# A change to a kernel

A Trainium2 kernel in Tile for eight cores. Each change is traced through the code before it is run; then its result is given, and at the end why.

## The inputs

From the reference program:

~~~python
D_MODEL = 1024
BATCH = 1
SEQ = 512
DEPTH = 2
N_EVEN = (DEPTH + 1) // 2
N_ODD = DEPTH // 2
GRID_W = 64
CONV_DIM = 512
CONV_WIDTH = 31
SSM_DIM = 512
SSM_GROUP = 16
SSM_GROUPS = SSM_DIM // SSM_GROUP
SSM_STATE = 64
MIX_DIM = CONV_DIM + SSM_DIM
AB_IN_DIM = 2 * CONV_DIM + SSM_DIM
NA_HEADS = 16
NA_HEAD_DIM = D_MODEL // NA_HEADS
NA_WIN_ROWS = 8
NA_WIN_COLS = 16
FFN_DIM = -(-(8 * D_MODEL) // (3 * 256)) * 256
NORM_EPS = 1e-6
LN_EPS = 1e-5
MASK_VALUE = -1e30
kernel_name = 'hybrid_conv_s5_natten_encoder'
~~~

The reference program's inputs, by name, type and shape, before any split over the cores:

~~~text
x: bfloat16 [1, 512, 1024]
mix_norm: bfloat16 [2, 1024]
ffn_norm: bfloat16 [2, 1024]
ffn_w_gate: bfloat16 [2, 1024, 2816]
ffn_w_up: bfloat16 [2, 1024, 2816]
ffn_w_down: bfloat16 [2, 2816, 1024]
ab_w_in: bfloat16 [1, 1024, 1536]
conv_w: bfloat16 [1, 31, 512]
conv_b: bfloat16 [1, 512]
conv_ln_g: bfloat16 [1, 512]
conv_ln_b: bfloat16 [1, 512]
ssm_lambda_re: bfloat16 [1, 2, 32, 64]
ssm_lambda_im: bfloat16 [1, 2, 32, 64]
ssm_log_step: bfloat16 [1, 2, 32]
ssm_b_re: bfloat16 [1, 2, 32, 64, 16]
ssm_b_im: bfloat16 [1, 2, 32, 64, 16]
ssm_c_re: bfloat16 [1, 2, 32, 16, 64]
ssm_c_im: bfloat16 [1, 2, 32, 16, 64]
ssm_d: bfloat16 [1, 512]
ssm_glu_w: bfloat16 [1, 512, 512]
ssm_glu_b: bfloat16 [1, 512]
ab_w_out: bfloat16 [1, 1024, 1024]
na_w_qkv: bfloat16 [1, 1024, 3072]
na_q_norm: bfloat16 [1, 64]
na_k_norm: bfloat16 [1, 64]
na_rpb: bfloat16 [1, 16, 15, 31]
na_w_out: bfloat16 [1, 1024, 1024]
~~~

## The kernel

This version passes the check below. Parts that the changes do not touch are left out, as marked.

~~~python
import ml_dtypes
import numpy as np
import concourse.bass as bass
import concourse.tile as tile
from concourse import mybir
BF = mybir.dt.bfloat16
HF = mybir.dt.float16
F32 = mybir.dt.float32
ACT = mybir.ActivationFunctionType
ALU = mybir.AluOpType
AX = mybir.AxisListType
GROUPS = [list(range(8))]
ALL = ("core_a", "core_b", "hbm")
NA, NR = 36, 64
C_M8, C_I8, C_ROT = 8 * NA, 8 * NA + 8, 8 * NA + 16
C_TH = C_ROT + 16 * NR
PADW = 80
MAGIC = 12582912.0
def input_shard_spec():
    return {
        "ffn_w_gate": (None, None, ALL),
        "ffn_w_up": (None, None, ALL),
        "ffn_w_down": (None, ALL, None),
        "conv_w": (None, None, ALL),
        "conv_b": (None, ALL),
        "ssm_lambda_re": (None, None, ALL, None),
        "ssm_lambda_im": (None, None, ALL, None),
        "ssm_log_step": (None, None, ALL),
        "ssm_b_re": (None, None, ALL, None, None),
        "ssm_b_im": (None, None, ALL, None, None),
        "ssm_c_re": (None, None, ALL, None, None),
        "ssm_c_im": (None, None, ALL, None, None),
        "ssm_d": (None, ALL),
        "na_rpb": (None, ALL, None, None),
    }
def _consts():
    ci = np.zeros((128, 192), np.float32)
    ci[:, 64:192] = np.eye(128)
    ci[np.arange(128), np.arange(128) % 64] = 1.0
    cb = np.zeros((128, 640 + 128), np.float32)
    q = np.arange(128)
    c16 = (q // 64) * 8 + q % 8
    def m(cols_q, kc):
        st = np.clip(cols_q - 8, 0, 48)
        ok = (kc[None, :] >= st[:, None]) & (kc[None, :] < st[:, None] + 16)
        return np.where(ok, 0.0, -1e30)
    def order(lo, n):
        return np.concatenate([np.tile(lo + 8 * i + np.arange(8), 8) for i in range(n // 8)])
    cb[:, 0:192] = m(c16, np.concatenate([order(0, 8), order(8, 16)]))
    cb[:, 192:448] = m(16 + c16, np.concatenate([order(8, 16), order(24, 16)]))
    cb[:, 448:640] = m(48 + c16, np.concatenate([order(40, 16), order(56, 8)]))
    pp = (7 - (q % 64) // 8) * 16 + 15 - c16
    cb[pp, 640 + q] = 1.0
    cb[pp, 0:640] = cb[q, 0:640].copy()
    ce = np.zeros((10, C_TH + 256), np.float32)
    e = ce[0:8, 0:8 * NA].reshape(8, 8, NA)
    rot = ce[:, C_ROT:C_TH].reshape(10, 2, 8, NR)
    for gd in range(8):
        bwd = gd >= 4
        pc, pe, k = np.arange(9), np.arange(8), np.arange(NR)
        e[gd, gd, 0:9] = e[gd, gd, 9:18] = (8 - pc) if bwd else pc
        e[gd, gd, 18:26] = e[gd, gd, 26:34] = pe if bwd else 7 - pe
        e[gd, gd, 34:36] = 1
        rot[gd, :, gd] = (NR - 1 - k) if bwd else k
        ce[gd, C_M8 + gd] = 8
        ce[gd, C_I8 + gd] = 1
    for h in range(2):
        o = ce[8 + h, 0:8 * NA].reshape(8, NA)
        o[:, 0:9] = 0.25 + h / 4
        o[:, 9:18] = 0.5 + h / 4
        o[:, 18:26] = 0.25 - h / 4
        o[:, 26:34] = 0.5 - h / 4
        o[:, 34] = 0.25
        rot[8 + h, 0] = 0.25
        ce[8 + h, C_TH:].reshape(2, 128)[:, 64 * h:64 * h + 64] = 1.0
    return ci, cb, ce
def kernel(tc, ins, outs):
    nc = tc.nc
    V, S, P, T = nc.vector, nc.scalar, nc.gpsimd, nc.tensor
    dma = nc.sync.dma_start
    ci_np, cb_np, ce_np = _consts()
    ce_d = nc.inline_tensor(ce_np, name="cec")
    ci_d = nc.inline_tensor(ci_np.astype(ml_dtypes.bfloat16), name="cic")
    cb_d = nc.inline_tensor(cb_np.astype(ml_dtypes.bfloat16), name="cbc")
    import contextlib
    with contextlib.ExitStack() as stack:
# ... lines 87 to 89 left out
        def tl(shape, dt, name, tag=None, bufs=None):
            if tag is None:
                return cur[0].tile(list(shape), dt, name=name)
            return (cur[0] if tag in ("part0", "part1", "rc0", "rc1", "act", "th", "ph", "rnd", "outaT", "outbT") else sb).tile(list(shape), dt, name=name, tag=tag, bufs=bufs)
        def ps(shape=(128, 512), dt=F32, name="pb"):
            return psp.tile(list(shape), dt, name=name, tag="bank")
        def mm(out, lhsT, rhs, start, stop):
            return T.matmul(out, lhsT, rhs, start=start, stop=stop)
        pid = nc.sync.partition_id()
        ENG = mybir.EngineType
        gate_info = mybir.DependencyInfo(mybir.DependencyClass.Sync, mybir.DependencyReason.DATA)
        def gated(inst, after):
            tc.add_manual_dep(inst.ins, after.ins.name, gate_info, reason="gate")
        ci = tl((128, 192), BF, "ci")
        cb = tl((128, 768), BF, "cb")
        VT = tl((128, 96), F32, "VT")
        ones = tl((128, 128), BF, "ones")
        identh = tl((128, 128), HF, "identh")
        bones = tl((128, 128), BF, "bones")
        eps = tl((128, 3), F32, "eps")
        bn = tl((128, 2, 8, 32), BF, "bn")
        wqkv = tl((128, 8, 3, 128), BF, "wqkv")
        wno = tl((128, 8, 1024), BF, "wno")
        wg = [tl((128, 8, 352), BF, f"wg{l}") for l in range(2)]
        wu = [tl((128, 8, 352), BF, f"wu{l}") for l in range(2)]
        wd = [tl((128, 3, 1024), BF, f"wd{l}") for l in range(2)]
        ident, id64 = ci[:, 64:192], ci[:, 0:64]
        x0 = tl((128, 8, 64), F32, "x0", tag="xres", bufs=3)
        def load_ffn(l, after=None):
            g, u, d = wg[l], wu[l], wd[l]
            def put(o, i):
                inst = dma(o, i)
                if after is not None:
                    gated(inst, after)
            for t_, nm in ((g, "ffn_w_gate"), (u, "ffn_w_up")):
                for q in range(2):
                    put(t_[:, 4 * q:4 * q + 4], ins[nm][l].rearrange("(k p) n -> p k n", p=128)[:, 4 * q:4 * q + 4])
            put(d[:, 0:2], ins["ffn_w_down"][l, 0:256].rearrange("(k p) n -> p k n", p=128))
            put(d[0:96, 2], ins["ffn_w_down"][l, 256:352])
        LNEXP, SILU = "natural_log_exp_and_others", "silu_and_others"
        chain = {"act": None}
        def table(name):
            if chain["act"] is None:
                return S.preload_act_table_set(name)
            with tc.issue_after(chain["act"].ins):
                return S.preload_act_table_set(name)
        def rms_gather(xT, gcol, nm, kmajor=False):
# ... lines 137 to 139 left out
            for q in hs:
                S.activation(sq[:, q], xT[:, q], ACT.Square)
                V.tensor_tensor(xg[:, q], xT[:, q],
                                VT[:, gcol + q.start:gcol + q.stop].unsqueeze(2).to_broadcast([128, 4, 64]), ALU.mult)
            pss = ps((128, 64))
            for k in range(8):
                mm(pss[:], ones[:], sq[:, k, :], k == 0, k == 7)
            warm(8)
            rs = tl((128, 64), F32, "rs" + nm, tag="rs", bufs=1)
            pre = table(LNEXP)
            with tc.issue_after(pre.ins):
                S.activation(rs[:], pss[:], ACT.Ln, bias=eps[:, 0:1], scale=1.0 / 1024)
            chain["act"] = S.activation(rs[:], rs[:], ACT.Exp, scale=-0.5)
            hT = [tl((128, 4, 64), HF, f"hT{i}{nm}", tag=f"hT{i}", bufs=1) for i in range(2)]
            hA = [tl((128, 4, 8, 64) if kmajor else (128, 8, 4, 64), HF, f"hA{i}{nm}", tag=f"hA{i}", bufs=2) for i in range(2)]
            pat = "R p k t -> S p k R t" if kmajor else "R p k t -> S p R k t"
            for i, q in enumerate(hs):
                chain["hT"] = V.tensor_tensor(hT[i][:], xg[:, q], rs[:].unsqueeze(1).to_broadcast([128, 4, 64]), ALU.mult)
            with tc.collective(replica_groups=GROUPS, shared_outs=[t[:] for t in hA], sems=2) as cc:
                for i in range(2):
                    cc.remote_dma_broadcast_einops(hA[i][:], hT[i][:], remote_sem=cc.sems[i], repeat=pat)
                for i in range(2):
                    cc.wait_inc(cc.sems[i], 16, acquire=[hA[i][:]])
            if kmajor:
                return lambda k: hA[k // 4][:, k % 4]
            return lambda k: hA[k // 4][:, :, k % 4, :]
        def a2a2(outs_, ins_, pattern):
            with tc.collective(replica_groups=GROUPS, shared_outs=[t[:] for t in outs_], sems=2) as cc:
                for i in range(2):
                    cc.remote_dma_broadcast_einops(outs_[i][:], ins_[i][:], remote_sem=cc.sems[i], rearrange=pattern)
                for i in range(2):
                    cc.wait_inc(cc.sems[i], 16, acquire=[outs_[i][:]])
        def warm(n):
            junk = ps((128, 512))
            for _ in range(n):
                mm(junk[:], ident, wsrc[0], True, True)
        def a2a(out, in_, pattern):
            with tc.collective(replica_groups=GROUPS, shared_outs=[out], sems=1) as cc:
                (recv,) = cc.sems
                cc.remote_dma_broadcast_einops(out, in_, remote_sem=recv, rearrange=pattern)
                cc.wait_inc(recv, 16, acquire=[out])
# ... lines 181 to 191 left out
        lst = tl((8, 1), BF, "lst")
        lraw = tl((8, 2, 64), BF, "lraw")
        ce = tl((10, C_TH + 256), F32, "ce")
        craw = tl((128, 2, 64), BF, "craw")
        braw = tl((64, 2, 8, 16), BF, "braw")
        win = tl((128, 8, 5, 64), BF, "win")
        adma(lst[:], ins["ssm_log_step"][0].rearrange("d g -> (d g)").unsqueeze(1))
        adma(lraw[:, 0, :], ins["ssm_lambda_re"][0].rearrange("d g n -> (d g) n"))
        adma(lraw[:, 1, :], ins["ssm_lambda_im"][0].rearrange("d g n -> (d g) n"))
        adma(ci[:], ci_d[:, :])
        adma(ce[:], ce_d[:, :])
        S.preload_act_table_set(LNEXP)
        pdma = nc.gpsimd.dma_start
# ... lines 205 to 214 left out
        for i, nm in enumerate(("ssm_b_re", "ssm_b_im")):
            dma(braw[:, i], ins[nm][0].rearrange("d g n c -> n (d g) c"))
        dma(vec2[0:15, :], ins["conv_w"][0, 0:30].rearrange("(m two) c -> m (two c)", two=2))
        dma(vec2[15:16, 0:64], ins["conv_w"][0, 30:31])
        dma(vec2[32:40, 0:64], ins["conv_ln_g"][0].rearrange("(r c) -> r c", c=64))
# ... lines 220 to 229 left out
        SG = tl((64, 4, 240), BF, "SG")
        P.memset(SG[:], 0.0)
        JJ = tl((128, 8, 112), BF, "JJ")
        P.memset(JJ[:], 0.0)
        apad = tl((128, 544), HF, "apad")
        P.memset(apad[:], 0.0)
        V.memset(ones[:], 1.0)
        wz = sb.tile([128, 512], BF, name="wz")
        V.memset(wz[:], 0.0)
        wsrc = [wz[:]]
        V.memset(eps[:, 0:1], 1e-6)
        V.memset(eps[:, 1:2], 1e-5)
        V.memset(eps[:, 2:3], MAGIC)
        V.memset(bones[:], 0.0)
        V.memset(bones[0:64, 0:64], 1.0)
        V.memset(bones[64:128, 64:128], 1.0)
        PR = tl((8, 3, 128), F32, "PR")
        t8 = tl((8, 2, 128), F32, "t8")
        dup = lambda a: a.unsqueeze(1).to_broadcast([8, 2, 64])
        two = lambda a: a.rearrange("p (h n) -> p h n", h=2)
        th1, th8 = ce[0:8, C_TH:C_TH + 128], ce[0:8, C_TH + 128:C_TH + 256]
        dt8 = tl((8, 1), F32, "dt8")
        S.activation(dt8[:], lst[:], ACT.Exp)
        V.tensor_scalar(two(t8[:, 0]), dup(lraw[:, 1, :]), dt8[:], 0.15915494309189535, ALU.mult, ALU.mult)
        V.tensor_scalar(t8[:, 1], t8[:, 0], MAGIC, MAGIC, ALU.add, ALU.subtract)
        V.tensor_tensor(th1, t8[:, 0], t8[:, 1], ALU.subtract)
        V.tensor_scalar(two(PR[:, 0]), dup(lraw[:, 0, :]), dt8[:], None, ALU.mult)
        V.tensor_scalar(t8[:, 0], th1, 8.0, None, ALU.mult)
        V.tensor_scalar(t8[:, 1], t8[:, 0], MAGIC, MAGIC, ALU.add, ALU.subtract)
        V.tensor_tensor(th8, t8[:, 0], t8[:, 1], ALU.subtract)
        for i in range(2):
            V.tensor_copy(two(PR[:, 1 + i]), dup(lraw[:, i, :]))
        pt = ps((128, 96), BF)
        T.transpose(pt[:, 0:16], vec1[:], ci[0:16, 64:80])
        V.tensor_copy(VT[:, 0:16], pt[:, 0:16])
        px = ps((128, 8, 64), BF)
        for k in range(8):
            T.transpose(px[:, k, :], xs[:, 128 * k:128 * k + 128], ci[0:64, 64:128])
        sq0 = tl((128, 8, 64), BF, "sq0", tag="sq", bufs=1)
        xg0 = tl((128, 8, 64), F32, "xg0", tag="xg", bufs=1)
        halves = [slice(0, 4), slice(4, 8)]
        for q in halves:
            S.activation(sq0[:, q], px[:, q], ACT.Square)
        for q in halves:
            V.tensor_tensor(xg0[:, q], px[:, q], VT[:, q].unsqueeze(2).to_broadcast([128, 4, 64]), ALU.mult)
        pss = ps((128, 64))
        for k in range(8):
            mm(pss[:], ones[:], sq0[:, k, :], k == 0, k == 7)
        rs0 = tl((128, 64), F32, "rs0", tag="rs", bufs=1)
        S.activation(rs0[:], pss[:], ACT.Ln, bias=eps[:, 0:1], scale=1.0 / 1024)
        S.activation(rs0[:], rs0[:], ACT.Exp, scale=-0.5)
        hT0 = [tl((128, 4, 64), HF, f"hT{i}0", tag=f"hT{i}", bufs=1) for i in range(2)]
        hA0 = [tl((128, 8, 4, 64), HF, f"hA{i}0", tag=f"hA{i}", bufs=2) for i in range(2)]
        for i, q in enumerate(halves):
            last = V.tensor_tensor(hT0[i][:], xg0[:, q], rs0[:].unsqueeze(1).to_broadcast([128, 4, 64]), ALU.mult)
        for hf in range(2):
            P.tensor_copy(win[:, :, 3 - 2 * hf, :], win[:, :, 2 - 2 * hf, :])
        with tc.collective(replica_groups=GROUPS, shared_outs=[t[:] for t in hA0], sems=2) as cc:
            for i in range(2):
                cc.remote_dma_broadcast_einops(hA0[i][:], hT0[i][:], remote_sem=cc.sems[i], repeat="R p k t -> S p R k t")
            for i in range(2):
                cc.wait_inc(cc.sems[i], 16, acquire=[hA0[i][:]])
        h0 = lambda k: hA0[k // 4][:, :, k % 4, :].rearrange("p s (r c) -> p r s c", c=8)
        glw = tl((128, 8, 512), BF, "glw")
        gated(dma(glw[64:128], ins["ssm_glu_w"][0].rearrange("(r p) n -> p r n", p=64)), last)
# ... lines 295 to 297 left out
                dma(wout[64 * hf:64 * hf + 64, 4 * q:4 * q + 4],
                    ins["ab_w_out"][0][512 * hf + 256 * q:512 * hf + 256 * q + 256].rearrange("(r p) n -> p r n", p=64))
        load_ffn(0)
        wq_v = ins["na_w_qkv"][0].rearrange("(k p) n -> p k n", p=128)
        for i in range(3):
            dma(wqkv[:, :, i, :], wq_v[:, :, bass.ds(pid * 128 + 1024 * i, 128)])
        dma(cb[:], cb_d[:, :])
        dma(rp[:, 24:55], ins["na_rpb"][0].rearrange("h r c -> (h r) c"))
        rpd = nc.dram_tensor("rpb_pad", [30, PADW], BF, kind="Internal")
        dma(rpd[:, :], rp[:])
        V.tensor_copy(SG[:, :, 112:128], ci[0:64, 0:64].rearrange("p (g c) -> p g c", g=4))
        pmg, pph = ps((128, 8, NA)), ps((128, 8, NA))
        mm(pmg[:], PR[:, 0, :], ce[0:8, 0:8 * NA], True, True)
        mm(pph[:], ce[:, C_TH:C_TH + 128], ce[:, 0:8 * NA], True, True)
        pq = ps((128, 3, 8))
        mm(pq[:, 0], PR[:, 0, :], ce[0:8, C_M8:C_I8], True, True)
        for i in range(2):
            mm(pq[:, 1 + i], PR[:, 1 + i, :], ce[0:8, C_I8:C_ROT], True, True)
        prot = [ps((128, 8, NR)) for _ in range(2)]
        for i in range(2):
            mm(prot[i][:], ce[:, C_TH + 128:C_TH + 256], ce[:, C_ROT + 512 * i:C_ROT + 512 * i + 512], True, True)
        pb = ps((128, 2, 8, 16))
        mm(pb[:], ci[0:64, 0:128], braw[:], True, True)
        pc = ps((128, 2, 8, 16))
        for i in range(2):
            for hf in range(2):
                mm(pc[64 * hf:64 * hf + 64, i], craw[:, i, :], ident, True, True)
        mg = tl((128, 8, NA), F32, "mg")
        S.activation(mg[:], pmg[:], ACT.Exp)
        m8 = tl((128, 8, 1), F32, "m8")
        S.activation(m8[:, :, 0], pq[:, 0], ACT.Exp)
        S.preload_act_table_set(SILU)
        rn = tl((128, 8, NA), F32, "rn")
        V.tensor_scalar(rn[:], pph[:], MAGIC, MAGIC, ALU.add, ALU.subtract)
        V.tensor_tensor(rn[:], pph[:], rn[:], ALU.subtract)
        sn = tl((128, 8, NA), F32, "sn")
        S.activation(sn[:], rn[:], ACT.Sin, scale=6.2831845)
        L2 = tl((128, 2, 8), F32, "L2")
        V.tensor_copy(L2[:], pq[:, 1:3])
        den = tl((128, 3, 8), F32, "den")
        V.tensor_tensor(den[:, 0:2], L2[:], L2[:], ALU.mult)
        V.tensor_tensor(den[:, 2], den[:, 0], den[:, 1], ALU.add)
        V.reciprocal(den[:, 2], den[:, 2])
        V.tensor_tensor(L2[:], L2[:], den[:, 2:3].to_broadcast([128, 2, 8]), ALU.mult)
        V.tensor_copy(identh[:], ident)
        dec = tl((128, 8, NR), F32, "dec")
        V.tensor_copy(dec[:], m8[:].to_broadcast([128, 8, NR]))
        V.memset(dec[:, 0:4, 0:1], 0.0)
        V.memset(dec[:, 4:8, NR - 1:NR], 0.0)
        ab = tl((128, 8, NA), F32, "ab")
        V.tensor_tensor(ab[:], sn[:], mg[:], ALU.mult)
        wide = {}
        for nm, lo, n in (("ga", 18, 8), ("de", 26, 8), ("al", 0, 9), ("be", 9, 9)):
            wide[nm] = tl((128, 8, n, 16), HF, "w" + nm)
            S.activation(wide[nm][:], ab[:, :, lo:lo + n].unsqueeze(3).to_broadcast([128, 8, n, 16]), ACT.Copy)
        co = tl((128, 8), F32, "co")
        V.tensor_scalar(co[:], ab[:, :, 34], -1.0, None, ALU.add)
        mA = tl((128, 2, 8), F32, "mA")
        mB = tl((128, 2, 8), F32, "mB")
        V.tensor_tensor(mA[:], L2[:], co[:].unsqueeze(1).to_broadcast([128, 2, 8]), ALU.mult)
        V.tensor_tensor(mB[:], L2[:, ::-1], ab[:, :, 35].unsqueeze(1).to_broadcast([128, 2, 8]), ALU.mult)
        cc1 = tl((128, 8), F32, "cc1")
        ci2 = tl((128, 2, 8), F32, "ci2")
        V.tensor_tensor(cc1[:], mA[:, 0], mB[:, 0], ALU.add)
        V.tensor_tensor(ci2[:, 0], mA[:, 1], mB[:, 1], ALU.subtract)
        V.tensor_tensor(ci2[:, 1], mB[:, 1], mA[:, 1], ALU.subtract)
        bt = tl((128, 2, 8, 16), F32, "bt")
        bu = tl((128, 2, 8, 16), F32, "bu")
        V.tensor_tensor(bt[:], pb[:], cc1[:].unsqueeze(1).unsqueeze(3).to_broadcast([128, 2, 8, 16]), ALU.mult)
        V.tensor_tensor(bu[:], pb[:, ::-1], ci2[:].unsqueeze(3).to_broadcast([128, 2, 8, 16]), ALU.mult)
        bc = tl((128, 2, 8, 16), HF, "bc")
        V.tensor_tensor(bc[:], bt[:], bu[:], ALU.add)
        def outer(eng, name, c0, c1, mats, op, nj):
            o = tl((128, 8, nj, 16), HF, name)
            t1 = tl((128, 8, nj, 16), HF, name + "a")
            bm = lambda a: a.unsqueeze(2).to_broadcast([128, 8, nj, 16])
            eng.tensor_tensor(t1[:], wide[c0][:], bm(mats[:, 0]), ALU.mult)
            eng.tensor_tensor(o[:], wide[c1][:], bm(mats[:, 1]), ALU.mult)
            eng.tensor_tensor(o[:], t1[:], o[:], op)
            return o
        Et = outer(V, "Et", "ga", "de", bc, ALU.add, 8)
        ct = tl((128, 2, 8, 16), HF, "ct")
        V.tensor_copy(ct[:], pc[:])
        bst = tl((128, 8, 16), HF, "bst")
        V.tensor_copy(bst[0:64], bc[0:64, 0])
        V.tensor_copy(bst[64:128], bc[64:128, 1])
        def zmm(p, i0, n, kh):
            for k in range(4 * kh, 4 * kh + 4):
                mm(p[:], win[:, k, i0:i0 + n, :].rearrange("p a b -> p (a b)"), h0(k), k == 0, k == 7)
        pu, pzg, pza = ps((64, 512)), ps((128, 512)), ps((128, 512))
        zmm(pu, 4, 1, 0)
        zmm(pzg, 2, 2, 0)
        zmm(pza, 0, 2, 0)
        T.transpose(pt[:, 32:96], vec2[:], ci[0:64, 64:128])
        T.transpose(pt[:, 16:32], vec3[:], ci[0:16, 64:80])
        pe = ps((128, 8, 128), HF)
        for g in range(8):
            T.transpose(pe[:, g, :], Et[:, g].rearrange("p j c -> p (j c)"), identh[:])
        E1 = tl((128, 8, 128), HF, "E1")
        E2 = tl((128, 8, 128), HF, "E2")
        rr = [tl((128, 8, NR), F32, f"rr{i}") for i in range(2)]
        rf = [tl((128, 8, NR), F32, f"rf{i}") for i in range(2)]
        tab = [tl((128, 8, NR), HF, f"tab{i}") for i in range(2)]
        for i in range(2):
            S.activation(rr[i][:], prot[i][:], ACT.Identity, bias=eps[:, 2:3])
            V.scalar_tensor_tensor(rf[i][:].rearrange("p g k -> p (g k)"), rr[i][:].rearrange("p g k -> p (g k)"), MAGIC,
                                   prot[i][:].rearrange("p g k -> p (g k)"), ALU.subtract, ALU.subtract)
        S.activation(E1[:], pe[:], ACT.Copy)
        ctab, stab = tab
        V.tensor_copy(VT[:, 16:96], pt[:, 16:96])
        idh = tl((128, 64), BF, "idh")
        V.tensor_scalar(idh[:], id64, 0.5, None, ALU.mult)
        dg = tl((128, 16, 64), BF, "dg")
        P.tensor_tensor(dg[:], idh[:].unsqueeze(1).to_broadcast([128, 16, 64]),
                        VT[:, 32:48].unsqueeze(2).to_broadcast([128, 16, 64]), ALU.mult)
        G1 = outer(V, "G1", "al", "be", ct, ALU.add, 9)
        dgd = tl((16, 4, 16), BF, "dgd")
        V.tensor_tensor(dgd[:], ci[0:16, 0:16].unsqueeze(1).to_broadcast([16, 4, 16]),
                        VT[0:16, 82:86].unsqueeze(2).to_broadcast([16, 4, 16]), ALU.mult)
        V.tensor_copy(E2[:, :, 0:64], pe[:, :, 64:128])
        V.tensor_scalar(E2[:, :, 64:128], pe[:, :, 0:64], -1.0, None, ALU.mult)
        G2 = outer(P, "G2", "be", "al", ct, ALU.subtract, 9)
        zmm(pu, 4, 1, 1)
        uT = tl((64, 64, 8), HF, "uT")
        S.activation(uT[:].rearrange("p k j -> p (k j)"), pu[:], ACT.Copy)
        zmm(pzg, 2, 2, 1)
        tz = tl((128, 512), HF, "tz")
        S.activation(tz[:], pzg[:], ACT.Tanh, scale=0.5)
        for i in range(2):
            S.activation(tab[i][:], rf[i][:], ACT.Sin, scale=-6.2831845)
        pU = ps((128, 4, 64))
        for g in range(4):
            for j in range(8):
                mm(pU[:, g, :], SG[:, g, 112 - 16 * j:240 - 16 * j], uT[:, :, j], j == 0, j == 7)
        U = tl((128, 4, 64), HF, "U")
        S.activation(U[:], pU[:], ACT.Copy)
        zmm(pza, 0, 2, 1)
        for hf in range(2):
            sl = slice(64 * hf, 64 * hf + 64)
            V.scalar_tensor_tensor(apad[sl, 15 - hf:527 - hf], tz[sl], 1.0, pza[sl], ALU.add, ALU.mult)
        pX = [ps((128, 8, 64)) for _ in range(2)]
        for E_, p in zip((E1, E2), pX):
            for gd in range(8):
                mm(p[:, gd, :], E_[:, gd, :], U[:, gd % 4, :], True, True)
        Kb = tl((16, 4, 15, 16), HF, "Kb")
        for q in range(2):
            pk = ps((16, 2, 15, 16))
            for gg in range(2):
                g = 2 * q + gg
                o = lambda a, b: pk[:, gg, a:b, :].rearrange("p l c -> p (l c)")
                r = lambda gd, a, b: G1[:, gd, a:b, :].rearrange("p l c -> p (l c)")
                mm(o(0, 8), bst[:, 4 + g, :], r(4 + g, 1, 9), True, False)
                mm(o(7, 8), bst[:, g, :], r(g, 0, 1), False, False)
                mm(o(7, 8), ci[0:16, 0:16], dgd[:, g, :], False, True)
                mm(o(8, 15), bst[:, g, :], r(g, 1, 8), True, True)
            S.activation(Kb[:, 2 * q:2 * q + 2], pk[:], ACT.Copy)
        m1 = tl((128, 8, 64), F32, "m1")
        m2 = tl((128, 8, 64), F32, "m2")
        V.tensor_tensor(m1[:], pX[0][:], ctab[:], ALU.mult)
        V.tensor_tensor(m2[:], pX[1][:], stab[:], ALU.mult)
        V.tensor_tensor(m1[:], m1[:], m2[:], ALU.add)
        W = tl((128, 8, 64), HF, "W")
        f = lambda t, a: t[:, 4 * a:4 * a + 4].rearrange("p g k -> p (g k)")
        V.tensor_tensor_scan(f(W, 0), f(dec, 0), f(m1, 0), 0.0, ALU.mult, ALU.add)
        V.tensor_tensor_scan(f(W, 1)[:, ::-1], f(dec, 1)[:, ::-1], f(m1, 1)[:, ::-1], 0.0, ALU.mult, ALU.add)
        P1 = tl((128, 8, 64), HF, "P1")
        P2 = tl((128, 8, 64), HF, "P2")
# ... lines 465 to 467 left out
        gdel = tl((8, 8, 64), BF, "gdel")
        V.tensor_scalar(gdel[:], ci[0:8, 0:8].unsqueeze(2).to_broadcast([8, 8, 64]), 0.5, None, ALU.mult)
        V.tensor_copy(x0[:], px[:])
        AY = tl((128, 512), HF, "AY")
        AR = tl((128, 8, 64), HF, "AR")
        tord = lambda a: a.rearrange("p (r s c) -> p s r c", r=8, s=8)
        sord = lambda a: a.rearrange("p (s r c) -> p s r c", r=8, s=8)
        pcv = ps((64, 512))
        for m in range(16):
            mm(pcv[:], dg[:, m, :], apad[:, 2 * m:2 * m + 512], m == 0, m == 15)
        ayc = S.activation(sord(AY[0:64]), tord(pcv[:]), ACT.Identity, bias=VT[0:64, 86:87])
        S.preload_act_table(ACT.Gelu_apprx_tanh)
        a2a(AR[0:64], AY[0:64].rearrange("p (s t) -> p s t", s=8), "R p S t -> S p R t")
        for q in range(4):
            ld = dma(wno[:, 2 * q:2 * q + 2], ins["na_w_out"][0].rearrange("(k p) n -> p k n", p=128)[:, 2 * q:2 * q + 2])
            if q == 0:
                gated(ld, ayc)
        pT = ps((128, 4, 128))
        for g in range(4):
            for j in range(8):
                mm(pT[:, g, :], SG[0:16, 0, 112 - 16 * j:240 - 16 * j],
                   Kb[:, g, 7 - j:15 - j, :].rearrange("p l c -> p (l c)"), j == 0, j == 7)
        TT = tl((128, 4, 128), HF, "TT")
        S.activation(TT[:], pT[:], ACT.Copy)
        pY = ps((128, 4, 64))
        for g in range(4):
            mm(pY[:, g, :], TT[:, g, :], U[:, g, :], True, False)
            fl = lambda t, gd, a: t[:, gd, a:a + 8, :].rearrange("p j c -> p (j c)")
            mm(pY[:, g, 1:64], fl(G1, g, 1), P1[:, g, 0:63], False, False)
            mm(pY[:, g, 1:64], fl(G2, g, 1), P2[:, g, 0:63], False, False)
            mm(pY[:, g, 0:63], fl(G1, 4 + g, 0), P1[:, 4 + g, 1:64], False, False)
            mm(pY[:, g, 0:63], fl(G2, 4 + g, 0), P2[:, 4 + g, 1:64], False, True)
        Yg = tl((128, 4, 64), HF, "Yg")
        S.activation(Yg[:], pY[:], ACT.Gelu_apprx_tanh)
        S.preload_act_table_set(LNEXP)
        warm(3)
        pm = ps((64, 64))
        for r in range(8):
            mm(pm[:], ones[0:64, 0:64], AR[0:64, r, :], r == 0, r == 7)
        mean = tl((64, 64), F32, "mean")
        V.tensor_scalar(mean[:], pm[:], 1.0 / 512, None, ALU.mult)
        xc = tl((64, 8, 64), F32, "xc")
        V.tensor_tensor(xc[:], AR[0:64], mean[:].unsqueeze(1).to_broadcast([64, 8, 64]), ALU.subtract)
        pyt = ps((128, 64, 8))
        for j in range(8):
            for g in range(4):
                mm(pyt[64:128, :, j], JJ[:, j, 48 - 16 * g:112 - 16 * g], Yg[:, g, :], g == 0, g == 3)
        last = V.tensor_copy(sord(AY[64:128]), tord(pyt[64:128].rearrange("p k j -> p (k j)")))
        a2a(AR[64:128], AY[64:128].rearrange("p (s t) -> p s t", s=8), "R p S t -> S p R t")
        warm(3)
        sqc = tl((64, 8, 64), BF, "sqc")
        S.activation(sqc[:], xc[:], ACT.Square)
        bt64 = lambda c: VT[0:64, c:c + 8].unsqueeze(2).to_broadcast([64, 8, 64])
        V.tensor_tensor(xc[:], xc[:], bt64(64), ALU.mult)
        pv = ps((64, 64))
        for r in range(8):
            mm(pv[:], ones[0:64, 0:64], sqc[:, r, :], r == 0, r == 7)
        pg = ps((128, 8, 64))
        mm(pg[64:128], glb[:], gdel[:], True, False)
        warm(3)
        rsv = tl((64, 64), F32, "rsv")
        S.activation(rsv[:], pv[:], ACT.Ln, bias=eps[0:64, 1:2], scale=1.0 / 512)
        S.activation(rsv[:], rsv[:], ACT.Exp, scale=-0.5)
        S.preload_act_table_set(SILU)
        V.tensor_tensor(xc[:], xc[:], rsv[:].unsqueeze(1).to_broadcast([64, 8, 64]), ALU.mult)
        mix = tl((128, 8, 64), HF, "mix")
        V.tensor_tensor(xc[:], xc[:], bt64(72), ALU.add)
        S.activation(mix[0:64], xc[:], ACT.Silu)
        for ro in range(8):
            for r in range(8):
                mm(pg[64:128, ro, :], glw[64:128, r, 64 * ro:64 * ro + 64], AR[64:128, r, :], False, ro == 7 and r == 7)
        warm(3)
        tg = tl((128, 8, 64), HF, "tg")
        chain["act"] = S.activation(tg[64:128], pg[64:128], ACT.Tanh)
        V.scalar_tensor_tensor(mix[64:128], tg[64:128], 1.0, AR[64:128], ALU.add, ALU.mult)
        def proj_res(w, src, x, nm):
            xn = tl((128, 8, 64), F32, "x" + nm, tag="xres", bufs=3)
            for dh in range(2):
                p = ps((128, 4, 64))
                for d in range(4 * dh, 4 * dh + 4):
                    for r in range(8):
                        mm(p[:, d - 4 * dh, :], w[:, r, 128 * d:128 * d + 128], src[:, r, :], r == 0, r == 7)
                q = slice(4 * dh, 4 * dh + 4)
                V.tensor_tensor(xn[:, q], p[:], x[:, q], ALU.add)
            return xn
        x1 = proj_res(wout, mix, x0, "1")
        region.__exit__(None, None, None)
        FT = ((0, 128), (128, 128), (256, 96))
# ... lines 556 to 578 left out
        def evac(i, out, p):
            if i % 2 == 0:
                S.activation(out, p, ACT.Copy)
            else:
                V.tensor_copy(out, p)
        def ffn(l, x, nm):
# ... lines 585 to 596 left out
            for dh in range(2):
                q = slice(4 * dh, 4 * dh + 4)
                p = ps((128, 4, 64))
                for r in range(8):
                    mm(p[:], ident, rc[dh][:, r], r == 0, r == 7)
                V.tensor_tensor(xn[:, q], p[:], x[:, q], ALU.add)
            return xn
        cur[0] = sb
# ... lines 605 to 607 left out
        BM = tl((128, 2, 640), BF, "BM")
        for h in range(2):
            for o, lo, n, kc in ((0, 0, 64, 8), (64, 64, 128, 16), (192, 0, 128, 0), (320, 128, 128, 16),
                                 (448, 0, 128, 0), (576, 128, 64, 16)):
                c = n // 8
                P.tensor_tensor(BM[:, h, o:o + n].rearrange("p (r j c) -> p r j c", j=8, c=8),
                                bn[:, h, :, kc:kc + c].rearrange("p j (r c) -> p r j c", c=8),
                                cb[:, o:o + n].rearrange("p (r j c) -> p r j c", j=8, c=8), ALU.add)
        qkg = tl((128, 2), F32, "qkg")
        V.tensor_scalar(qkg[:, 0:1], VT[:, 80:81], 0.125, None, ALU.mult)
        V.tensor_copy(qkg[:, 1:2], VT[:, 81:82])
        qz = tl((128, 2, 8, 64), HF, "qz")
        P.memset(qz[64:128, 0], 0.0)
        P.memset(qz[0:64, 1], 0.0)
        hk = rms_gather(x2, 8, "1", kmajor=True)
        with tc.manual_schedule(engines={ENG.PE, ENG.Activation}):
            pqk = [ps((128, 512)) for _ in range(2)]
# ... lines 625 to 628 left out
            VB = ((0, 1), (1, 2), (3, 2), (5, 2), (7, 1))
# ... lines 630 to 632 left out
            def vproj(i):
                c0, cn = VB[i]
                p = pv_[0:64 * cn, i] if i < 4 else pv5[0:64 * cn]
                for k in range(8):
                    mm(p, hk(k)[:, c0:c0 + cn, :].rearrange("p r t -> p (r t)"), wqkv[:, k, 2, :], k == 0, k == 7)
# ... lines 638 to 643 left out
            pn = [ps((128, 512)) for _ in range(2)]
            mm(pn[0][:], bones[:], sqs[0][:], True, True)
            vproj(1)
            mm(pn[1][:], bones[:], sqs[1][:], True, True)
            for i in range(2, 5):
                vproj(i)
            for i in range(2):
                sd = tl((128, 512), F32, f"qsd{i}")
                S.activation(sd[:], pn[i][:], ACT.Ln, bias=eps[:, 0:1], scale=1.0 / 64)
                chain["act"] = S.activation(sd[:], sd[:], ACT.Exp, scale=-0.5)
                if i == 0:
                    V.scalar_tensor_tensor(kn[:], pqk[1][:], qkg[:, 1:2], sd[:], ALU.mult, ALU.mult)
                else:
                    for h in range(2):
                        hs = slice(64 * h, 64 * h + 64)
# ... lines 659 to 664 left out
            OT = tl((128, 8, 64), HF, "OT")
            st = {}
            def scores(b):
# ... lines 668 to 671 left out
                for h in range(2):
                    mm(p[:, h, 0:tw], cb[:, 640:768], BM[:, h, bo:bo + tw], True, False)
                    mm(p[:, h, 0:tw], qz[:, h, 2 * b:2 * b + 2, :].rearrange("p r t -> p (r t)"),
                       kn[:, 64 * VB[b][0]:64 * VB[b][0] + tw], False, True)
                nm = tl((128, 2), F32, f"nm{b}")
                V.tensor_reduce(nm[:], p[:, :, 0:tw], axis=AX.X, op=ALU.max, negate=True)
                pr = tl((128, 2, 256), BF, f"pr{b}")
                sm = tl((128, 2), F32, f"sm{b}")
# ... lines 680 to 685 left out
            def trans(b):
                wid, pr = st[b]
                ptp = ps((128, 2, 2, 128), BF)
                pts = tl((128, 2, 2, 128), BF, f"pts{b}")
                for i in range(2):
                    for h in range(2):
                        w0 = (0, wid[0])[i]
                        T.transpose(ptp[0:wid[i], i, h, :], pr[:, h, w0:w0 + wid[i]], ident)
                for i in range(2):
                    evac(i, pts[0:wid[i], i], ptp[0:wid[i], i])
                st[b] = (wid, pts)
            def av(b):
                wid, pts = st[b]
                pO = ps((128, 2, 128))
                for h in range(2):
                    for i in range(2):
                        mm(pO[:, h], vt[b + i][:], pts[0:wid[i], i, h, :], i == 0, i == 1)
                for h in range(2):
                    hs = slice(64 * h, 64 * h + 64)
                    evac(h, OT[hs, 2 * b:2 * b + 2, :].rearrange("p r t -> p (r t)"), pO[hs, h])
# ... lines 706 to 717 left out
        OR = tl((128, 8, 64), HF, "OR")
# ... lines 719 to 723 left out
        XR = tl((128, 8, 64), HF, "XR")
# ... lines 725 to 759 left out
~~~

## The check

Each version is built for the chip and then run in the instruction-level simulator with its race detector on. The run must end, and the outputs must be finite and agree with the reference within bounds. A version can fail by a data race, a semaphore race, a deadlock, NaN or inf, wrong values, a read of memory that it has not written, or a refusal by the build. The simulator fills memory that was never written with NaN and refuses most reads of bytes that still belong to an earlier tile. Tile gives a tile its slot at its first write; tiles of one tag take their slots in the order in which the code first writes them, while other ready work may be reordered; a deadlock over slots is found when the kernel is built.

## Change 1, to the kernel above

~~~diff
--- before.py
+++ after.py
@@ -12,8 +12,8 @@
 GROUPS = [list(range(8))]
 ALL = ("core_a", "core_b", "hbm")
 NA, NR = 36, 64
-C_M8, C_I8, C_ROT = 8 * NA, 8 * NA + 8, 8 * NA + 16
-C_TH = C_ROT + 16 * NR
+C_ROT = 8 * NA
+C_TH = C_ROT + 8 * NR
 PADW = 80
 MAGIC = 12582912.0
 def input_shard_spec():
@@ -54,16 +54,14 @@
     cb[pp, 0:640] = cb[q, 0:640].copy()
     ce = np.zeros((10, C_TH + 256), np.float32)
     e = ce[0:8, 0:8 * NA].reshape(8, 8, NA)
-    rot = ce[:, C_ROT:C_TH].reshape(10, 2, 8, NR)
+    rot = ce[:, C_ROT:C_TH].reshape(10, 8, NR)
     for gd in range(8):
         bwd = gd >= 4
         pc, pe, k = np.arange(9), np.arange(8), np.arange(NR)
         e[gd, gd, 0:9] = e[gd, gd, 9:18] = (8 - pc) if bwd else pc
         e[gd, gd, 18:26] = e[gd, gd, 26:34] = pe if bwd else 7 - pe
         e[gd, gd, 34:36] = 1
-        rot[gd, :, gd] = (NR - 1 - k) if bwd else k
-        ce[gd, C_M8 + gd] = 8
-        ce[gd, C_I8 + gd] = 1
+        rot[gd, gd] = (NR - 1 - k) if bwd else k
     for h in range(2):
         o = ce[8 + h, 0:8 * NA].reshape(8, NA)
         o[:, 0:9] = 0.25 + h / 4
@@ -71,7 +69,6 @@
         o[:, 18:26] = 0.25 - h / 4
         o[:, 26:34] = 0.5 - h / 4
         o[:, 34] = 0.25
-        rot[8 + h, 0] = 0.25
         ce[8 + h, C_TH:].reshape(2, 128)[:, 64 * h:64 * h + 64] = 1.0
     return ci, cb, ce
 def kernel(tc, ins, outs):
@@ -106,7 +103,7 @@
         ones = tl((128, 128), BF, "ones")
         identh = tl((128, 128), HF, "identh")
         bones = tl((128, 128), BF, "bones")
-        eps = tl((128, 3), F32, "eps")
+        eps = tl((128, 4), F32, "eps")
         bn = tl((128, 2, 8, 32), BF, "bn")
         wqkv = tl((128, 8, 3, 128), BF, "wqkv")
         wno = tl((128, 8, 1024), BF, "wno")
@@ -240,10 +237,12 @@
         V.memset(eps[:, 0:1], 1e-6)
         V.memset(eps[:, 1:2], 1e-5)
         V.memset(eps[:, 2:3], MAGIC)
+        V.memset(eps[:, 3:4], 1.5707963)
         V.memset(bones[:], 0.0)
         V.memset(bones[0:64, 0:64], 1.0)
         V.memset(bones[64:128, 64:128], 1.0)
-        PR = tl((8, 3, 128), F32, "PR")
+        PR = tl((8, 128), F32, "PR")
+        lrl = tl((8, 2, 128), BF, "lrl")
         t8 = tl((8, 2, 128), F32, "t8")
         dup = lambda a: a.unsqueeze(1).to_broadcast([8, 2, 64])
         two = lambda a: a.rearrange("p (h n) -> p h n", h=2)
@@ -253,12 +252,12 @@
         V.tensor_scalar(two(t8[:, 0]), dup(lraw[:, 1, :]), dt8[:], 0.15915494309189535, ALU.mult, ALU.mult)
         V.tensor_scalar(t8[:, 1], t8[:, 0], MAGIC, MAGIC, ALU.add, ALU.subtract)
         V.tensor_tensor(th1, t8[:, 0], t8[:, 1], ALU.subtract)
-        V.tensor_scalar(two(PR[:, 0]), dup(lraw[:, 0, :]), dt8[:], None, ALU.mult)
+        V.tensor_scalar(two(PR[:]), dup(lraw[:, 0, :]), dt8[:], None, ALU.mult)
         V.tensor_scalar(t8[:, 0], th1, 8.0, None, ALU.mult)
         V.tensor_scalar(t8[:, 1], t8[:, 0], MAGIC, MAGIC, ALU.add, ALU.subtract)
         V.tensor_tensor(th8, t8[:, 0], t8[:, 1], ALU.subtract)
         for i in range(2):
-            V.tensor_copy(two(PR[:, 1 + i]), dup(lraw[:, i, :]))
+            V.tensor_copy(two(lrl[:, i]), dup(lraw[:, i, :]))
         pt = ps((128, 96), BF)
         T.transpose(pt[:, 0:16], vec1[:], ci[0:16, 64:80])
         V.tensor_copy(VT[:, 0:16], pt[:, 0:16])
@@ -307,15 +306,13 @@
         dma(rpd[:, :], rp[:])
         V.tensor_copy(SG[:, :, 112:128], ci[0:64, 0:64].rearrange("p (g c) -> p g c", g=4))
         pmg, pph = ps((128, 8, NA)), ps((128, 8, NA))
-        mm(pmg[:], PR[:, 0, :], ce[0:8, 0:8 * NA], True, True)
+        mm(pmg[:], PR[:], ce[0:8, 0:8 * NA], True, True)
         mm(pph[:], ce[:, C_TH:C_TH + 128], ce[:, 0:8 * NA], True, True)
-        pq = ps((128, 3, 8))
-        mm(pq[:, 0], PR[:, 0, :], ce[0:8, C_M8:C_I8], True, True)
+        pq = ps((128, 2, 8))
         for i in range(2):
-            mm(pq[:, 1 + i], PR[:, 1 + i, :], ce[0:8, C_I8:C_ROT], True, True)
-        prot = [ps((128, 8, NR)) for _ in range(2)]
-        for i in range(2):
-            mm(prot[i][:], ce[:, C_TH + 128:C_TH + 256], ce[:, C_ROT + 512 * i:C_ROT + 512 * i + 512], True, True)
+            mm(pq[:, i], lrl[:, i, :], ci[0:8, 0:8], True, True)
+        prot = ps((128, 8, NR))
+        mm(prot[:], ce[:, C_TH + 128:C_TH + 256], ce[:, C_ROT:C_TH], True, True)
         pb = ps((128, 2, 8, 16))
         mm(pb[:], ci[0:64, 0:128], braw[:], True, True)
         pc = ps((128, 2, 8, 16))
@@ -324,8 +321,6 @@
                 mm(pc[64 * hf:64 * hf + 64, i], craw[:, i, :], ident, True, True)
         mg = tl((128, 8, NA), F32, "mg")
         S.activation(mg[:], pmg[:], ACT.Exp)
-        m8 = tl((128, 8, 1), F32, "m8")
-        S.activation(m8[:, :, 0], pq[:, 0], ACT.Exp)
         S.preload_act_table_set(SILU)
         rn = tl((128, 8, NA), F32, "rn")
         V.tensor_scalar(rn[:], pph[:], MAGIC, MAGIC, ALU.add, ALU.subtract)
@@ -333,7 +328,7 @@
         sn = tl((128, 8, NA), F32, "sn")
         S.activation(sn[:], rn[:], ACT.Sin, scale=6.2831845)
         L2 = tl((128, 2, 8), F32, "L2")
-        V.tensor_copy(L2[:], pq[:, 1:3])
+        V.tensor_copy(L2[:], pq[:])
         den = tl((128, 3, 8), F32, "den")
         V.tensor_tensor(den[:, 0:2], L2[:], L2[:], ALU.mult)
         V.tensor_tensor(den[:, 2], den[:, 0], den[:, 1], ALU.add)
@@ -341,7 +336,8 @@
         V.tensor_tensor(L2[:], L2[:], den[:, 2:3].to_broadcast([128, 2, 8]), ALU.mult)
         V.tensor_copy(identh[:], ident)
         dec = tl((128, 8, NR), F32, "dec")
-        V.tensor_copy(dec[:], m8[:].to_broadcast([128, 8, NR]))
+        V.tensor_copy(dec[:, 0:4], mg[:, 0:4, 8:9].to_broadcast([128, 4, NR]))
+        V.tensor_copy(dec[:, 4:8], mg[:, 4:8, 0:1].to_broadcast([128, 4, NR]))
         V.memset(dec[:, 0:4, 0:1], 0.0)
         V.memset(dec[:, 4:8, NR - 1:NR], 0.0)
         ab = tl((128, 8, NA), F32, "ab")
@@ -376,6 +372,12 @@
             eng.tensor_tensor(o[:], t1[:], o[:], op)
             return o
         Et = outer(V, "Et", "ga", "de", bc, ALU.add, 8)
+        V.tensor_copy(VT[:, 16:96], pt[:, 16:96])
+        idh = tl((128, 64), BF, "idh")
+        V.tensor_scalar(idh[:], id64, 0.5, None, ALU.mult)
+        dg = tl((128, 16, 64), BF, "dg")
+        dgi = P.tensor_tensor(dg[:], idh[:].unsqueeze(1).to_broadcast([128, 16, 64]),
+                        VT[:, 32:48].unsqueeze(2).to_broadcast([128, 16, 64]), ALU.mult)
         ct = tl((128, 2, 8, 16), HF, "ct")
         V.tensor_copy(ct[:], pc[:])
         bst = tl((128, 8, 16), HF, "bst")
@@ -387,44 +389,39 @@
         pu, pzg, pza = ps((64, 512)), ps((128, 512)), ps((128, 512))
         zmm(pu, 4, 1, 0)
         zmm(pzg, 2, 2, 0)
-        zmm(pza, 0, 2, 0)
         T.transpose(pt[:, 32:96], vec2[:], ci[0:64, 64:128])
         T.transpose(pt[:, 16:32], vec3[:], ci[0:16, 64:80])
+        zmm(pza, 0, 2, 0)
         pe = ps((128, 8, 128), HF)
         for g in range(8):
             T.transpose(pe[:, g, :], Et[:, g].rearrange("p j c -> p (j c)"), identh[:])
         E1 = tl((128, 8, 128), HF, "E1")
         E2 = tl((128, 8, 128), HF, "E2")
-        rr = [tl((128, 8, NR), F32, f"rr{i}") for i in range(2)]
-        rf = [tl((128, 8, NR), F32, f"rf{i}") for i in range(2)]
         tab = [tl((128, 8, NR), HF, f"tab{i}") for i in range(2)]
-        for i in range(2):
-            S.activation(rr[i][:], prot[i][:], ACT.Identity, bias=eps[:, 2:3])
-            V.scalar_tensor_tensor(rf[i][:].rearrange("p g k -> p (g k)"), rr[i][:].rearrange("p g k -> p (g k)"), MAGIC,
-                                   prot[i][:].rearrange("p g k -> p (g k)"), ALU.subtract, ALU.subtract)
+        rr = tl((128, 8, NR), F32, "rr")
+        rf = tl((128, 8, NR), F32, "rf")
+        fg = lambda a: a[:].rearrange("p g k -> p (g k)")
+        S.activation(rr[:], prot[:], ACT.Identity, bias=eps[:, 2:3])
+        V.scalar_tensor_tensor(fg(rf), fg(rr), MAGIC, fg(prot), ALU.subtract, ALU.subtract)
+        S.activation(rr[:], rf[:], ACT.Abs)
         S.activation(E1[:], pe[:], ACT.Copy)
         ctab, stab = tab
-        V.tensor_copy(VT[:, 16:96], pt[:, 16:96])
-        idh = tl((128, 64), BF, "idh")
-        V.tensor_scalar(idh[:], id64, 0.5, None, ALU.mult)
-        dg = tl((128, 16, 64), BF, "dg")
-        P.tensor_tensor(dg[:], idh[:].unsqueeze(1).to_broadcast([128, 16, 64]),
-                        VT[:, 32:48].unsqueeze(2).to_broadcast([128, 16, 64]), ALU.mult)
         G1 = outer(V, "G1", "al", "be", ct, ALU.add, 9)
         dgd = tl((16, 4, 16), BF, "dgd")
         V.tensor_tensor(dgd[:], ci[0:16, 0:16].unsqueeze(1).to_broadcast([16, 4, 16]),
                         VT[0:16, 82:86].unsqueeze(2).to_broadcast([16, 4, 16]), ALU.mult)
         V.tensor_copy(E2[:, :, 0:64], pe[:, :, 64:128])
         V.tensor_scalar(E2[:, :, 64:128], pe[:, :, 0:64], -1.0, None, ALU.mult)
-        G2 = outer(P, "G2", "be", "al", ct, ALU.subtract, 9)
+        with tc.issue_after(dgi.ins):
+            G2 = outer(P, "G2", "be", "al", ct, ALU.subtract, 9)
         zmm(pu, 4, 1, 1)
         uT = tl((64, 64, 8), HF, "uT")
         S.activation(uT[:].rearrange("p k j -> p (k j)"), pu[:], ACT.Copy)
         zmm(pzg, 2, 2, 1)
         tz = tl((128, 512), HF, "tz")
         S.activation(tz[:], pzg[:], ACT.Tanh, scale=0.5)
-        for i in range(2):
-            S.activation(tab[i][:], rf[i][:], ACT.Sin, scale=-6.2831845)
+        S.activation(tab[0][:], rr[:], ACT.Sin, bias=eps[:, 3:4], scale=-6.2831845)
+        S.activation(tab[1][:], rf[:], ACT.Sin, scale=-6.2831845)
         pU = ps((128, 4, 64))
         for g in range(4):
             for j in range(8):
@@ -489,6 +486,13 @@
                    Kb[:, g, 7 - j:15 - j, :].rearrange("p l c -> p (l c)"), j == 0, j == 7)
         TT = tl((128, 4, 128), HF, "TT")
         S.activation(TT[:], pT[:], ACT.Copy)
+        pm = ps((64, 64))
+        for r in range(8):
+            mm(pm[:], ones[0:64, 0:64], AR[0:64, r, :], r == 0, r == 7)
+        mean = tl((64, 64), F32, "mean")
+        V.tensor_scalar(mean[:], pm[:], 1.0 / 512, None, ALU.mult)
+        xc = tl((64, 8, 64), F32, "xc")
+        V.tensor_tensor(xc[:], AR[0:64], mean[:].unsqueeze(1).to_broadcast([64, 8, 64]), ALU.subtract)
         pY = ps((128, 4, 64))
         for g in range(4):
             mm(pY[:, g, :], TT[:, g, :], U[:, g, :], True, False)
@@ -500,14 +504,6 @@
         Yg = tl((128, 4, 64), HF, "Yg")
         S.activation(Yg[:], pY[:], ACT.Gelu_apprx_tanh)
         S.preload_act_table_set(LNEXP)
-        warm(3)
-        pm = ps((64, 64))
-        for r in range(8):
-            mm(pm[:], ones[0:64, 0:64], AR[0:64, r, :], r == 0, r == 7)
-        mean = tl((64, 64), F32, "mean")
-        V.tensor_scalar(mean[:], pm[:], 1.0 / 512, None, ALU.mult)
-        xc = tl((64, 8, 64), F32, "xc")
-        V.tensor_tensor(xc[:], AR[0:64], mean[:].unsqueeze(1).to_broadcast([64, 8, 64]), ALU.subtract)
         pyt = ps((128, 64, 8))
         for j in range(8):
             for g in range(4):
~~~

### Trace

1. Hunks in the diff's order.
 - Constants: `C_M8`, `C_I8` vanish; `C_ROT` = 288, `C_TH` = 800; `ce` becomes 10 x 1056 fp32.
 - `_consts`: `rot` becomes (10, 8, 64); its 0.25 phase row and the 8 and 1 columns go.
 - `eps` grows to four columns; column 3 is set to 1.5707963.
 - `PR` becomes (8, 128); new bf16 `lrl` (8, 2, 128) holds the lambda copies.
 - PSUM tiles of tag "bank": `pq` becomes (128, 2, 8); `prot` becomes one tile.
 - `m8` goes; `L2` reads all of `pq`; `dec` reads `mg`.
 - The `VT[:, 16:96]` copy, `idh` and `dg` move up to just after `Et`.
 - `zmm(pza, 0, 2, 0)` moves below the two transposes into `pt`.
 - `rr`, `rf` become single tiles, with an Abs; `tab[0]` uses a Sin with a bias; `G2` is queued behind `dgi`.
 - `pm`, `mean`, `xc` move above `pY`; a `warm(3)` goes.

2. Constant layout. Does anything still index the removed columns? `pmg` and `pph` read columns 0 to 287. `prot` reads 288 to 799, which is 512 columns and fills one 2 KiB bank in fp32. `th1` and `th8` are 800:928 and 928:1056, inside the 1056 columns. `ce_d` is built from the same array, so the sizes agree.

3. `dec` from `mg`. Row `gd` of `e` at index 8 is 8 for a forward group (`pc` = 8), and at index 0 is 8 - 0 = 8 for a backward one. `mg` is exp of `PR` times those, which is what exp of the old `C_M8` column gave. Groups 0 to 3 take `8:9` and groups 4 to 7 take `0:1`, matching `bwd = gd >= 4`. `mg` is written by `S.activation(mg[:], pmg[:], ACT.Exp)` earlier. The values are equal.

4. `lrl`. It is written for i = 0 and 1 by `V.tensor_copy(two(lrl[:, i]), dup(lraw[:, i, :]))`, before the matmuls. Both operands, `lrl` and `ci[0:8, 0:8]`, are bf16 at partition 0. Is the 8 x 8 corner an identity? `ci[np.arange(128), np.arange(128) % 64] = 1.0` gives ones on its diagonal only. `lraw` is already bf16, so nothing is rounded, and `pq[:, i]` takes 8 columns. Both `pq` groups are single matmuls with start and stop, so clearing the bits of the bank by the second does not spoil the data of the first.

5. The tables. `prot` now holds k times `th8`, with zeros in rows 8 and 9 of `rot`. `rf` = (rr - MAGIC) - prot = round(p) - p, between -0.5 and 0.5. `tab[1]` = sin(-2 pi rf), unchanged. `tab[0]` = sin(pi/2 - 2 pi |rf|) = cos(2 pi rf), with an argument from -pi/2 to pi/2. The old table was a sine of the angle shifted by a quarter turn, the same cosine. Abs writes `rr` after the `scalar_tensor_tensor` has read it; Tile orders that write after the read. The Trainium skill's page on ScalarE says abs is filler in every table set, so the Silu set is no obstacle there. `eps[:, 3:4]` is written by a memset at the start. No fault in these lines.

6. The moved copy. The line now stands after `Et`:
 `V.tensor_copy(VT[:, 16:96], pt[:, 16:96])`
 Who writes `pt[:, 16:96]` before it? `pt = ps((128, 96), BF)` is followed by `T.transpose(pt[:, 0:16], vec1[:], ci[0:16, 64:80])`, which covers columns 0 to 15, and by the copy of those 16 columns. The other printed writers are `T.transpose(pt[:, 32:96], vec2[:], ci[0:64, 64:128])` and `T.transpose(pt[:, 16:32], vec3[:], ci[0:16, 64:80])`. In the new text both stand after `zmm(pzg, 2, 2, 0)`, which is below the moved copy. In the old text the copy stood below them, after the `E1` activation.

7. Could the scheduler still run the transposes first? Tile derives dependencies from the order in which the code issues accesses. Traced in that order, the copy finds no earlier writer of columns 16 to 95, so it gets no read-after-write edge on the two transposes. The two transposes then find an earlier reader of the same bytes and get a write-after-read edge on the copy. The copy is thus forced ahead of the transposes on every schedule. The lines left out between `pt` and `Et` are only 295 to 297, inside the loop that loads `wout`; their printed continuation is `dma` calls, and the skill's PSUM page states that DMA cannot touch PSUM.

8. What do the bytes hold? Does the first transpose set more than its columns? Its output is 16 bf16 columns, 32 bytes per partition, an even count at a 4-byte boundary, so it fills eight whole words. Columns 16 to 95, bytes 32 to 191, are untouched. No printed PSUM tile is written before `pt`: `warm` is only defined above it. The copy therefore reads 80 columns in 128 partitions that the version has not written, which the simulator holds as NaN.

9. Consequences. The values land in `VT[:, 16:96]`. `VT[:, 32:48]` goes into `dg` by the GpSimd multiply, `VT[0:16, 82:86]` into `dgd`, and 64:80 and 86 into the convolution branch. Nothing printed rewrites `VT[:, 16:96]` later, so the parameters transposed from `vec2` and `vec3` never reach it. The outputs would not recover even if the read were let through.

10. Remaining places. `issue_after(dgi.ins)` adds a same-engine edge from `G2`'s GpSimd instructions to an earlier GpSimd instruction, and `dgi` does not depend on `G2`, so there is no cycle. `G2` keeps its own inputs `ct` and `wide`. `dg` on GpSimd reads SBUF only.
 `pm` reads `AR[0:64]` after the `a2a` into those partitions, whose `wait_inc` acquires them. `xc` reads `mean`, written two lines earlier. `pY` follows in program order and takes the next "bank" slot; none of its inputs waits on `mean` or `xc`, and `pm` is drained by the `mean` line without needing `pY`. The removed `warm(3)` only fills a junk bank. The pool's line is left out, so the number of banks is not counted here.

11. Weighing. The constants, `dec`, `lrl` and the cosine hold up. The read in step 6 happens on every schedule, before any output exists. Its first symptom is a read of PSUM bytes never written; NaN downstream follows from the same fault. The forecast is a failure by a read of unwritten memory, with NaN as the nearest rival label.

Verdict before the run: it reads memory that it has not written, or goes out of bounds (chance of passing: 3 in 100).

### Result

The version read memory that it had not written, or went out of bounds.

~~~text
concourse.bass_interp.WorkerFailure: Worker process crashed during simulation: 1 (exit code 1), 2 (exit code 1), 3 (exit code 1), 4 (exit code 1), 5 (exit code 1), 6 (exit code 1), 7 (exit code 1), 8 (exit code 1)
Worker 1 raised RuntimeError: Attempt to read data for psum tensor pb_195 (id: 1) accessed memory that's uninitialized
(The other workers' errors are in this exception's `raised`, and on stderr.)
~~~

## Why change 1 failed

Another version passed the same check. Against the failing version:

~~~diff
--- before.py
+++ after.py
@@ -371,6 +371,15 @@
             eng.tensor_tensor(o[:], wide[c1][:], bm(mats[:, 1]), ALU.mult)
             eng.tensor_tensor(o[:], t1[:], o[:], op)
             return o
+        def zmm(p, i0, n, kh):
+            for k in range(4 * kh, 4 * kh + 4):
+                mm(p[:], win[:, k, i0:i0 + n, :].rearrange("p a b -> p (a b)"), h0(k), k == 0, k == 7)
+        pu, pzg, pza = ps((64, 512)), ps((128, 512)), ps((128, 512))
+        zmm(pu, 4, 1, 0)
+        zmm(pzg, 2, 2, 0)
+        T.transpose(pt[:, 32:96], vec2[:], ci[0:64, 64:128])
+        T.transpose(pt[:, 16:32], vec3[:], ci[0:16, 64:80])
+        zmm(pza, 0, 2, 0)
         Et = outer(V, "Et", "ga", "de", bc, ALU.add, 8)
         V.tensor_copy(VT[:, 16:96], pt[:, 16:96])
         idh = tl((128, 64), BF, "idh")
@@ -383,15 +392,6 @@
         bst = tl((128, 8, 16), HF, "bst")
         V.tensor_copy(bst[0:64], bc[0:64, 0])
         V.tensor_copy(bst[64:128], bc[64:128, 1])
-        def zmm(p, i0, n, kh):
-            for k in range(4 * kh, 4 * kh + 4):
-                mm(p[:], win[:, k, i0:i0 + n, :].rearrange("p a b -> p (a b)"), h0(k), k == 0, k == 7)
-        pu, pzg, pza = ps((64, 512)), ps((128, 512)), ps((128, 512))
-        zmm(pu, 4, 1, 0)
-        zmm(pzg, 2, 2, 0)
-        T.transpose(pt[:, 32:96], vec2[:], ci[0:64, 64:128])
-        T.transpose(pt[:, 16:32], vec3[:], ci[0:16, 64:80])
-        zmm(pza, 0, 2, 0)
         pe = ps((128, 8, 128), HF)
         for g in range(8):
             T.transpose(pe[:, g, :], Et[:, g].rearrange("p j c -> p (j c)"), identh[:])
~~~

The change moves `V.tensor_copy(VT[:, 16:96], pt[:, 16:96])` to just after `Et`, but leaves `T.transpose(pt[:, 32:96], vec2[:], ...)` and `T.transpose(pt[:, 16:32], vec3[:], ...)` further down. Before the copy, the printed code writes only `pt[:, 0:16]`, so 80 of the 96 columns have no writer. Tile takes dependencies from the order in which the code issues accesses: the copy gets no edge from the later transposes, and they instead wait for the copy to have read. The read of unwritten PSUM is therefore certain. The message names `pb_195`, a tile of `ps`, but neither columns nor instruction. The repair below settles that it is this read: it moves one block of code, and the copy out of `pt` is the only PSUM read whose writers that move puts in front of it. The deciding rule, that a reader must follow its writer in the code, comes from Tile's tracking; the refusal comes from the message.

In the kernel before the change, the same copy stood below both transposes, and that order protected it.

The first hunk of the repair puts `zmm` and both transposes above `Et`; the second deletes the old place. The copy then has a true read-after-write dependency, so this is a cure. A chip would be harmed: the PSUM page says nothing resets PSUM data within a process, so `VT` would take leftovers, feeding `dg`, `dgd` and the later norms (not run).

The trace in hindsight. The forecast was right. Step 6 decided it by asking who writes `pt[:, 16:96]` before the moved copy; step 7 showed that no schedule could rescue the order. Recounted: columns 16 to 95 are 80 bf16 columns, bytes 32 to 191; `C_ROT` is 288, `C_TH` 800, width 1056. Step 7 allows for the left-out lines 295 to 297 by their printed `dma` continuation, and step 8 limits itself to printed tiles. The result settles the doubt of step 11 between a refused read and NaN: the read itself was refused. The passing version shows that the cosine table, `dec` and the moved `pm` hold in the simulator.

To carry over. When a copy out of a tile is moved up, list the writers of every column it reads and check that each still precedes it in the code, because Tile turns a later writer into one that waits for the read.
